# Transformer layer with differential paged attention, mLSTM heads and feed-forward blocks

A Trainium2 kernel in Tile, and a series of changes to it. Each change is traced through the code, then its result is given.

The kernel runs a mixing stage and feed-forward blocks on the residual X, with projections on TensorE as products of F32R high and low parts. In mix, run issues one projection half at a time and then calls side.step(), which resumes the running generators of every queue once, at most the queue's width of them, in the order in which they were added. Those generators hold the attention blocks, the mLSTM heads, the mLSTM sample heads and the paged sample attention, so their VectorE, ScalarE and GpSimd work lies between the projection matmuls. Tiles come from pools in which one tag shares bufs slots: hd for per-head keys and values, wk and pg for working tiles, and three PSUM pools, of which aux has three slots. Tile derives the semaphores from the accesses, and a tile waits at its first write for a slot of its tag.

## The inputs

The reference program's inputs, by name, type and shape:

~~~text
x_prompt: float32 [1, 512, 1024]
x_sample: float32 [8, 4, 1024]
cache_k: float32 [1, 40, 128, 4, 128]
cache_v: float32 [1, 40, 128, 4, 128]
state_C: float32 [1, 8, 4, 128, 128]
state_n: float32 [1, 8, 4, 128]
state_m: float32 [1, 8, 4]
page_table: int32 [8, 4]
rel_bias: float32 [32, 4]
norm_gains: float32 [1, 6, 1024]
ffn_w_gate: float32 [1, 2, 1024, 2816]
ffn_w_up: float32 [1, 2, 1024, 2816]
ffn_w_down: float32 [1, 2, 2816, 1024]
w_in: float32 [1, 1024, 3592]
b_gates: float32 [1, 2, 4]
lam_q: float32 [1, 2, 64]
lam_k: float32 [1, 2, 64]
attn_norm: float32 [1, 128]
mlstm_norm: float32 [1, 128]
w_out: float32 [1, 1024, 1024]
~~~

## The kernel

This version passes the check below. Parts that the changes do not touch are left out, as marked.

~~~python
import math
from contextlib import ExitStack
import numpy as np
import concourse.bass as bass
import concourse.tile as tile
from concourse import mybir
from concourse.bass import IndirectOffsetOnAxis
F32 = mybir.dt.float32
F32R = mybir.dt.float32r
I32 = mybir.dt.int32
AF = mybir.ActivationFunctionType
ALU = mybir.AluOpType
AX = mybir.AxisListType
PSUM = bass.MemoryType.PSUM
D = 1024
SEQ = 512
NB = 8
NT = 4
NS = NB * NT
T = SEQ + NS
HA = 288
HB = T - HA
BLOCKS = (((0, 128), (128, 128), (256, 32)), ((288, 128), (416, 128)))
PAST = 512
PAGE = 128
NPG = PAST // PAGE
H = 4
DH = 128
DQ = 64
FFN = 2816
KT = D // 128
KF = FFN // 128
LATE = 10
WK = 4
A_STEPS = 5
KEPT = 3
TAIL = 3
SETUP = "t00 t01 t02 t03 t04 h00 h01 a00 h02 a01 t05 h03 a02 t06 t07 w00 m04 h04 w04 w10 d03 h05 a05 m14 h06 w14 d04 a06 h07 a07 t10 t11 m04 t12 m14 w20 w24 h10 d10 m21 t13 h11 d11 m21 t14 h12 d12 m21 t15 h13 d13 m21 t16 h14 d14 m21 t17 h15 d15 m21 h16 d16 m21 h17 d17 m21 s01"
MLX = 1
NQ = 2
GSTEP = 2
AHEAD = 3
NBK = 32
MAXD = 128
EPS = 1e-6
NEG = -1.0e30
LAM0 = 0.8 - 0.6 * math.exp(-0.3 * 0)
def _bucket(n):
    n = np.maximum(n, 0)
    me = NBK // 2
    ratio = np.maximum(n, me).astype(np.float32) / np.float32(me)
    large = me + (np.log(ratio).astype(np.float32) / np.float32(math.log(MAXD / me))
                  * np.float32(NBK - me)).astype(np.int32)
    return np.where(n < me, n, np.minimum(large, NBK - 1))
class _Pack:
    def __init__(self):
        self.cols = {}
        self.parts = []
        self.w = 0
    def add(self, name, a):
        a = np.asarray(a, np.float32)
        self.cols[name] = (self.w, a.shape[0], a.shape[1])
        self.parts.append((self.w, a))
        self.w += a.shape[1]
    def array(self):
        out = np.zeros((128, self.w), np.float32)
        for o, a in self.parts:
            out[:a.shape[0], o:o + a.shape[1]] = a
        return out
def _constants():
    P = np.arange(128)
# ... lines 72 to 99 left out
    su.add("rstm", np.tile(s[None, :] % NT != 0, (H, 1)))
    su.add("rsta", np.tile(np.where(s[None, :] % NT == 0, NEG, 0.0), (H, 1)))
# ... lines 102 to 109 left out
class _Side:
    def __init__(self):
        self.queues = {}
        self.active = {}
        self.width = {}
    def queue(self, name, width):
        self.queues[name] = []
        self.active[name] = []
        self.width[name] = width
    def add(self, name, gen):
        self.queues[name].append(gen)
# ... lines 121 to 128 left out
    def drain_queue(self, name):
        while self.queues[name] or self.active[name]:
            self.step()
    def drain(self):
        while any(self.queues.values()) or any(self.active.values()):
            self.step()
def _take(gen, n):
    for _ in range(n):
        next(gen)
def _run(*gens):
    while gens:
        gens = [g for g in gens if next(g, StopIteration) is not StopIteration]
class _Builder:
    def __init__(self, tc, ins, outs, ctx):
        self.tc = tc
        self.nc = tc.nc
        self.i = ins
        self.o = outs
        self.ctx = ctx
        self.cb, self.cm, self.cs = _constants()
    def cols(self, half):
        return slice(0, HA) if half == 0 else slice(HA, T)
    def hw(self, half):
        return HA if half == 0 else HB
    def load_raw(self, src, cols):
        nk = src.shape[1]
        t = self.raw.tile([128, 8, 256], F32, name="raw")
        self.nc.sync.dma_start(out=t[:, 0:nk, 0:cols], in_=src)
        return t
# ... lines 158 to 168 left out
    def w_tiles(self, pool=None):
        return [(pool or self.wt).tile([128, WK, 128], F32R, name=name) for name in ("wh", "wl")]
# ... lines 171 to 179 left out
    def mmh(self, ps, w, hs, half):
        hh, hl = hs[half][:2]
        return self.mm3(ps, w, lambda k: hh[:, k, :], lambda k: hl[:, k, :], 0, True, KT)
    def acc_tile(self, half):
        return self.acc.tile([128, 512], F32, name="acc")[:, 0:self.hw(half)]
    def smp_tile(self, half):
        return self.smp.tile([128, 512], F32, name="smp")[:, 0:self.hw(half)]
    def ps_tile(self):
        return self.aux.tile([128, 512], F32, name="aux")
    def table(self):
        self.tc.keep_in_program_order(self.nc.scalar.preload_act_table_set("natural_log_exp_and_others"))
    def rstd_act(self, src, dim, out):
        nc = self.nc
        n = out.shape[0]
        nc.scalar.activation(out=out, in_=src, func=AF.Ln, scale=1.0 / dim, bias=self.eps[0:n, 0:1])
        nc.scalar.activation(out=out, in_=out, func=AF.Exp, scale=-0.5)
    def rstd(self, ss, n, out):
        ps = self.ps_tile()
        self.nc.tensor.matmul(ps[:, 0:n], lhsT=self.ones, rhs=ss, start=True, stop=True)
        self.rstd_act(ps[:, 0:n], D, out)
    def h_tiles(self, half):
        n = self.hw(half)
        return [self.h8.tile([128, KT, HA], F32R, name="h8")[:, :, 0:n] for _ in range(2)]
    def h_high(self, half, k, gi, hh, xk=None):
        xk = self.X[:, k, self.cols(half)] if xk is None else xk
        self.nc.scalar.activation(out=hh[:, k, :], in_=xk, func=AF.Copy, scale=self.gain[:, gi * KT + k:gi * KT + k + 1])
    def h_low(self, half, k, gi, hh, hl, xk=None):
        xk = self.X[:, k, self.cols(half)] if xk is None else xk
        self.nc.vector.scalar_tensor_tensor(out=hl[:, k, :], in0=xk, scalar=self.gain[:, gi * KT + k:gi * KT + k + 1],
                                            in1=hh[:, k, :].bitcast(F32), op0=ALU.mult, op1=ALU.subtract)
    def h_sums(self, hs, half):
        nc = self.nc
        n = self.hw(half)
        ss = self.tmp.tile([128, HA], F32, name="ssp%d" % half, bufs=1)[:, 0:n]
        for k in range(KT):
            sq = ss if k == 0 else self.tmp.tile([128, HA], F32, name="sq", bufs=3)[:, 0:n]
# ... lines 216 to 220 left out
    def rs(self, hs, half):
        hh, hl, ss, r = hs[half]
        if r is None:
            r = self.rp.tile([128, HA], F32, name="r%d" % half)[:, 0:self.hw(half)]
            self.rstd(ss, self.hw(half), r)
            hs[half] = (hh, hl, ss, r)
        return r
    def post_tiles(self, pool, name):
        self.yt = [pool.tile([128, KT, HA], F32, name=name)[:, :, 0:self.hw(half)] for half in range(2)]
        self.ssp = [self.tmp.tile([128, HA], F32, name="ssp%d" % half, bufs=1)[:, 0:self.hw(half)] for half in range(2)]
    def post_evac(self, ps, m, half, gi, first, hold=False):
# ... lines 232 to 234 left out
        sq = ss if first else self.tmp.tile([128, HA], F32, name="sqe")[:, 0:self.hw(half)]
# ... lines 236 to 240 left out
    def bridge_rstd(self, half):
        r = self.tmp.tile([128, HA], F32, name="rpost", bufs=1)[:, 0:self.hw(half)]
        self.rstd(self.ssp[half], self.hw(half), r)
        return r
# ... lines 245 to 265 left out
    def ffn_views(self, li):
        return [self.i[n][0, li].rearrange("(k p) m -> p k m", p=128)
                for n in ("ffn_w_gate", "ffn_w_up", "ffn_w_down")]
    def ffn_first(self, li, between=None):
        raws = [self.raw.tile([128, 8, 256], F32, name="raw") for _ in range(2)]
# ... lines 271 to 291 left out
    def u_tiles(self, li, ctx):
        up = ctx.enter_context(self.tc.tile_pool(name="u%d" % li, bufs=1))
        fp = ctx.enter_context(self.tc.tile_pool(name="ft%d" % li, bufs=2))
        return up.tile([128, KF, T], F32R, name="uh%d" % li), self.u_rows(up, li, 0, KF - LATE), fp
    def u_rows(self, pool, li, m0, m1):
        t = pool.tile([128, m1 - m0, T], F32R, name="ul%d_%d" % (li, m0))
        return [t[:, m, :] for m in range(m1 - m0)]
    def ffn(self, li, hs, ws, gpost, finish, before=None, u=None, lead=None, done=None):
# ... lines 300 to 302 left out
        def weight():
            return ready.pop(0) if ready else next(gen)
        with ExitStack() as ctx:
            uh, ul, fp = u or self.u_tiles(li, ctx)
            sgs = {}
            def gate_out(pg, m, half, early=False):
                n = self.hw(half)
                sg = fp.tile([128, HA], F32, name="sg", bufs=3)[:, 0:n]
                nc.vector.tensor_tensor(out=sg, in0=pg, in1=self.rs(hs, half), op=ALU.mult)
                if early:
                    t = self.tmp.tile([128, HA], F32, name="sqe")[:, 0:n]
# ... lines 314 to 320 left out
            def upper_out(pu, m, half):
                sl = self.cols(half)
                sg = sgs.pop((m, half))
                uu = fp.tile([128, HA], F32, name="uu", bufs=1)[:, 0:self.hw(half)]
# ... lines 325 to 328 left out
            def gate(m, half, w):
                pg = self.acc_tile(half)
                _run(self.mmh(pg, w, hs, half))
                gate_out(pg, m, half)
            def upper(m, half, w):
                pu = self.acc_tile(half)
                _run(self.mmh(pu, w, hs, half))
                upper_out(pu, m, half)
# ... lines 337 to 366 left out
            ul.extend(self.u_rows(ctx.enter_context(self.tc.tile_pool(name="ul%d" % li, bufs=1)), li, KF - LATE, KF))
# ... lines 368 to 375 left out
            def tiles(m):
                cs = slice(m * 128, m * 128 + 128)
                ra = self.raw.tile([128, 16, 128], F32, name="raw")
                nc.sync.dma_start(out=ra, in_=wd[:, 0:16, cs])
                rb = self.raw.tile([128, 16, 128], F32, name="raw")
                nc.sync.dma_start(out=rb[:, 0:6, :], in_=wd[:, 16:22, cs])
                for k0, nk in groups:
                    yield k0, self.split(ra[:, k0:] if k0 < 16 else rb[:, k0 - 16:], nk, 0)
            def product(m, halves, ws, hold=False):
                ps = [self.acc_tile(half) for half in halves]
                for k0, w in ws:
# ... lines 387 to 420 left out
    def memory(self):
        nc, tc, ec = self.nc, self.tc, self.ctx.enter_context
        self.per = ec(tc.tile_pool(name="per", bufs=1))
        self.h8 = ec(tc.tile_pool(name="h8", bufs=4))
        self.raw = ec(tc.tile_pool(name="raw", bufs=2))
        self.wt = ec(tc.tile_pool(name="wt", bufs=24 // WK))
        self.tmp = ec(tc.tile_pool(name="tmp", bufs=2))
        self.rp = ec(tc.tile_pool(name="rp", bufs=1))
        self.acc = ec(tc.tile_pool(name="accp", bufs=3, space=PSUM))
        self.aux = ec(tc.tile_pool(name="auxp", bufs=3, space=PSUM))
        self.smp = ec(tc.tile_pool(name="smpp", bufs=2, space=PSUM))
        per = self.per
        self.X = per.tile([128, KT, T], F32, name="X")
        self.base = per.tile([128, self.cb.w], F32, name="base")
        self.ident = self.base[:, 0:128]
        self.gain = per.tile([128, 48], F32, name="gain")
        self.ones = per.tile([128, 128], F32, name="ones")
        nc.vector.memset(self.ones, 1.0)
        self.eps = per.tile([128, 1], F32, name="eps")
        nc.vector.memset(self.eps, EPS)
    def setup(self):
# ... lines 442 to 447 left out
        early = self.tc.tile_pool(name="early", bufs=1)
        pool = early.__enter__()
        xt = pool.tile([128, 5, D], F32, name="xt")
        gt = pool.tile([48, 128], F32, name="gt")
# ... lines 452 to 457 left out
        def second():
            for b, (t0, n) in enumerate(BLOCKS[1]):
                n0 = min(t0 + n, SEQ) - t0
                nc.sync.dma_start(out=xt[0:n0, 3 + b, :], in_=xp[t0:t0 + n0, :])
            nc.sync.dma_start(out=xt[n0:n0 + NS, 4, :], in_=xs)
# ... lines 463 to 478 left out
        def parts(half, k):
            hh, hl = hs[half][:2]
            self.h_high(half, k, 0, hh, xps[half, k])
            self.h_low(half, k, 0, hh, hl, xps[half, k])
        def copy(half, k, f):
            f(out=self.X[:, k, self.cols(half)], in_=xps.pop((half, k)))
        def sums(*halves):
            _run(*(self.h_sums(hs, half) for half in halves))
# ... lines 487 to 489 left out
        def split(a, k0):
            w[a].extend(self.split(first[a % 2][:, k0:], WK, a // 2 * 128))
        def step(a, n):
            _take(products[a], n)
# ... lines 494 to 518 left out
    def mix_consts(self, mp, gk):
        nc = self.nc
        i = self.i
        self.mc = mp.tile([128, self.cm.w], F32, name="mixc")
        nc.sync.dma_start(out=self.mc, in_=i["c_mix"])
        w = self.cs.cols["oh"][0]
        sc = gk.tile([128, w], F32, name="setupc")
        nc.sync.dma_start(out=sc, in_=i["c_setup"][:, 0:w])
        lq = gk.tile([2, 2, DQ], F32, name="lq")
        nc.gpsimd.dma_start(out=lq[:, 0, :], in_=i["lam_q"][0])
        nc.gpsimd.dma_start(out=lq[:, 1, :], in_=i["lam_k"][0])
        self.hg = mp.tile([128, 2], F32, name="hg")
        nc.gpsimd.dma_start(out=self.hg[:, 0:1], in_=i["attn_norm"].rearrange("o d -> d o"))
        nc.gpsimd.dma_start(out=self.hg[:, 1:2], in_=i["mlstm_norm"].rearrange("o d -> d o"))
        pt = gk.tile([128, NB * NPG], I32, name="pt")
# ... lines 534 to 536 left out
        def mcv(name):
            o, r, w = self.cm.cols[name]
            return self.mc[0:r, o:o + w]
        def scv(name):
            o, r, w = self.cs.cols[name]
            return sc[0:r, o:o + w]
        self.mcv, self.scv = mcv, scv
        rows = gk.tile([128, 2], I32, name="rows")
        nc.vector.tensor_copy(out=rows, in_=scv("rows"))
        self.strip = mp.tile([128, H, 256], F32, name="strip")
# ... lines 547 to 549 left out
        self.sbias = mp.tile([128, 256], F32, name="sbias")
# ... lines 551 to 553 left out
        lp = gk.tile([2, DQ], F32, name="lp")
        le = gk.tile([2, 1], F32, name="le")
# ... lines 556 to 561 left out
        self.nlam = mp.tile([128, 1], F32, name="nlam")
        nc.vector.tensor_scalar(out=self.nlam, in0=ps[:, 0:1], scalar1=-1.0, scalar2=-LAM0, op0=ALU.mult, op1=ALU.add)
        self.lamsel = mp.tile([128, 1], F32, name="lamsel")
# ... lines 565 to 567 left out
        ptf = gk.tile([128, NB * NPG], F32, name="ptf")
        nc.vector.tensor_copy(out=ptf, in_=pt)
        nc.vector.tensor_scalar(out=ptf, in0=ptf, scalar1=float(PAGE), scalar2=mcv("pcol"), op0=ALU.mult, op1=ALU.add)
        self.idx = mp.tile([128, NB * NPG], I32, name="idx")
        nc.vector.tensor_copy(out=self.idx, in_=ptf)
    def bias_new(self, mp):
        self.sbnew = mp.tile([128, 2, NS], F32, name="sbnew")
        nm = self.mcv("newmask").rearrange("p (g b t) -> p g b t", g=2, b=NB)
        for g in range(2):
            self.nc.vector.tensor_tensor(out=self.sbnew[:, g, :].rearrange("p (b t) -> p b t", b=NB), in0=nm[:, g],
                                         in1=self.sbias[:, 128:128 + NT].unsqueeze(1).to_broadcast([128, NB, NT]), op=ALU.add)
        yield
    def gate_weights(self):
        nc = self.nc
        win = self.i["w_in"][0].rearrange("(k p) m -> p k m", p=128)
        raw = self.rp.tile([128, 8, 8], F32, name="raw_gates")
        nc.sync.dma_start(out=raw, in_=win[:, :, 28 * 128:28 * 128 + 8])
        w = []
        for k0 in range(0, KT, WK):
            wh = self.wt.tile([128, WK, 128], F32R, name="wh")
# ... lines 588 to 605 left out
    def gates(self, mp, gk, ig, lf):
# ... lines 607 to 609 left out
        bg = gk.tile([H, 2], F32, name="bg")
        nc.gpsimd.dma_start(out=bg, in_=i["b_gates"][0].rearrange("a h -> h a"))
        m0 = gk.tile([H, NB], F32, name="m0")
# ... lines 613 to 615 left out
        e = gk.tile([H, T], F32, name="e")
# ... lines 617 to 621 left out
        m = gk.tile([H, T], F32, name="m")
# ... lines 623 to 625 left out
        S = slice(SEQ, T)
# ... lines 627 to 629 left out
        d0 = gk.tile([H, NS], F32, name="d0")
        d1 = gk.tile([H, NS], F32, name="d1")
# ... lines 632 to 634 left out
        t8 = gk.tile([H, NB], F32, name="t8")
# ... lines 636 to 639 left out
        ml = gk.tile([H, NB], F32, name="ml")
        nc.vector.tensor_copy(out=ml, in_=m[:, S].rearrange("h (b t) -> h b t", b=NB)[:, :, NT - 1])
        nc.gpsimd.dma_start(out=self.o["m_sample"][0].rearrange("b h -> h b"), in_=ml)
        row_r = gk.tile([H, T], F32, name="row_r")
        w = gk.tile([H, T], F32, name="row_w")
# ... lines 645 to 654 left out
        ce = gk.tile([36, T], F32, name="ce")
# ... lines 656 to 658 left out
        self.rw = mp.tile([36, 2, SEQ], F32R, name="rw")
# ... lines 660 to 664 left out
        self.sel36 = mp.tile([36, H, 128], F32R, name="sel36")
# ... lines 666 to 673 left out
        self.ccol = mp.tile([128, 4, H], F32, name="ccol")
        nc.vector.tensor_copy(out=self.ccol, in_=pv[:, :, 0:H])
        self.ecol = mp.tile([128, 4, H], F32, name="ecol")
        nc.vector.tensor_copy(out=self.ecol, in_=pv[:, :, 32:32 + H])
        cs = gk.tile([NS, H], F32, name="ccols")
        nc.vector.tensor_copy(out=cs, in_=ps[0:NS, 144:144 + H])
        ex = gk.tile([H, 3, H, NS], F32, name="ex")
        dl = self.scv("delta").rearrange("a (h t) -> a h t", h=H)
        es = gk.tile([H, NS], F32, name="es")
# ... lines 683 to 689 left out
        self.sw = mp.tile([128, H, NS], F32, name="sw")
        nc.vector.tensor_copy(out=self.sw, in_=ps[:, 128:256].rearrange("p (h t) -> p h t", h=H))
        self.ecs = mp.tile([128, 1], F32, name="ecs")
        nc.vector.tensor_copy(out=self.ecs, in_=ps[:, 256:257])
        ds = mp.tile([NS, H, NS], F32, name="ds")
# ... lines 695 to 699 left out
        wl_ = gk.tile([NS, H, NS], F32, name="wlast")
        nc.vector.tensor_tensor(out=wl_, in0=ds, in1=self.scv("lastm").unsqueeze(1).to_broadcast([NS, H, NS]), op=ALU.mult)
        self.wss = mp.tile([NS, H], F32, name="wss")
        nc.vector.tensor_reduce(out=self.wss, in_=wl_, axis=AX.X, op=ALU.add)
        nst = gk.tile([NS, 128], F32, name="nst")
# ... lines 705 to 707 left out
        self.ncol = mp.tile([128, NS], F32, name="ncol")
        nc.vector.tensor_copy(out=self.ncol, in_=ps[:, 0:NS])
    def w_in_tile(self, mt):
        win = self.i["w_in"][0].rearrange("(k p) m -> p k m", p=128)
        return self.split(self.load_raw(win[:, :, mt * 128:mt * 128 + 128], 128), KT, 0)
    def proj_half(self, w, hs, dst, half, scale):
        ps = self.acc_tile(half)
        _run(self.mmh(ps, w, hs, half))
        self.proj_out(ps, hs, dst, half, scale)
# ... lines 717 to 723 left out
    def proj_to(self, w, hs, dst, scale):
        for half in range(2):
            self.proj_half(w, hs, dst, half, scale)
            yield
    def tok_major(self, src, dst):
        nc = self.nc
        ps = self.ps_tile()
        for b in range(4):
            nc.tensor.transpose(ps[:, b * 128:b * 128 + 128], src[:, b * 128:b * 128 + 128], self.ident)
        nc.scalar.copy(out=dst, in_=ps.rearrange("p (b d) -> p b d", b=4))
    def head_out(self, y, rows, which):
        nc = self.nc
        ps = self.ps_tile()
        nc.tensor.transpose(ps[:, 0:128], y, self.ident)
        nc.vector.tensor_scalar(out=rows, in0=ps[:, 0:128], scalar1=self.hg[:, which:which + 1], scalar2=None, op0=ALU.mult)
    def attn_head(self, h, k, v, side):
        nc = self.nc
        hd = self.hd
        kt = hd.tile([128, 4, 128], F32, name="kt")
        vt = hd.tile([128, 4, 132], F32, name="vt")
        for qb in range(4):
            side.add("attn", self.attn_block(h, qb, self.X[:, 4 + h, :], k, vt))
        self.tok_major(v, vt[:, :, 0:128])
        nc.gpsimd.dma_start(out=self.o["v_prompt"][0, 0].rearrange("(b p) h d -> p b h d", p=128)[:, :, h, :],
                            in_=vt[:, :, 0:128])
        yield
        self.tok_major(k, kt)
        nc.gpsimd.dma_start(out=self.o["k_prompt"][0, 0].rearrange("(b p) h d -> p b h d", p=128)[:, :, h, :], in_=kt)
        nc.vector.tensor_copy(out=self.kas[:, h, :], in_=k[:, SEQ:T])
        nc.vector.tensor_copy(out=self.vas[:, h, :], in_=v[:, SEQ:T])
        self.new_keys += 1
    def qz_diag(self, c, h):
        a = self.qz[c * 64:c * 64 + 64, 0, h, 4 * c:4 * c + 4]
        return bass.AP(tensor=a.tensor, offset=a.offset, ap=[a.ap[0], [4 * H * 32, 2], [H * 32 + 8, 4], [1, NT]])
    def attn_block(self, h, qb, q, k, vt):
        nc = self.nc
        wk = self.wk
        n = (qb + 1) * 128
        P = []
        z = wk.tile([128, 6], F32, name="z", bufs=6)
        for c in range(2):
            ps = self.ps_tile()
            nc.tensor.matmul(ps[:, 0:n], lhsT=q[c * 64:c * 64 + 64, qb * 128:qb * 128 + 128],
                             rhs=k[c * 64:c * 64 + 64, 0:n], start=True, stop=True)
            L = wk.tile([128, 512], F32, name="L", bufs=5)
            f = max(n - 256, 0)
            strip = self.strip[:, h, :]
            if f:
                nc.vector.tensor_tensor_reduce(L[:, 0:f], ps[:, 0:f], strip[:, 0:1].to_broadcast([128, f]), 1.0, -3.0e38,
                                               ALU.add, ALU.max, z[:, 4 + c:5 + c])
            nc.vector.tensor_tensor_reduce(L[:, f:n], ps[:, f:n], strip[:, 256 - n + f:256], 1.0,
                                           z[:, 4 + c:5 + c] if f else -3.0e38, ALU.add, ALU.max, z[:, c:c + 1])
            nc.vector.tensor_scalar_mul(z[:, c:c + 1], z[:, c:c + 1], -1.0)
            nc.scalar.activation(out=L[:, 0:n], in_=L[:, 0:n], func=AF.Exp, bias=z[:, c:c + 1],
                                 accum_out=z[:, 2 + c:3 + c])
            P.append(L)
        nc.vector.reciprocal(out=z[:, 2:4], in_=z[:, 2:4])
        nc.vector.tensor_tensor(out=z[:, 3:4], in0=z[:, 3:4], in1=self.nlam, op=ALU.mult)
        nc.vector.tensor_scalar(out=P[1][:, 0:n], in0=P[1][:, 0:n], scalar1=z[:, 3:4], scalar2=None, op0=ALU.mult)
        nc.vector.scalar_tensor_tensor(out=P[0][:, 0:n], in0=P[0][:, 0:n], scalar=z[:, 2:3], in1=P[1][:, 0:n],
                                       op0=ALU.mult, op1=ALU.add)
        yield
        yield
        ps = self.ps_tile()
        for kb in range(qb + 1):
            nc.tensor.transpose(ps[:, kb * 128:kb * 128 + 128], P[0][:, kb * 128:kb * 128 + 128], self.ident)
        aT = wk.tile([128, 512], F32, name="aT", bufs=2)
        nc.scalar.copy(out=aT[:, 0:n], in_=ps[:, 0:n])
        yield
        po = self.ps_tile()
        for kb in range(qb + 1):
            nc.tensor.matmul(po[:, 0:128], lhsT=aT[:, kb * 128:kb * 128 + 128], rhs=vt[:, kb, 0:128],
                             start=kb == 0, stop=kb == qb)
        y = wk.tile([128, 128], F32, name="y", bufs=3)
        nc.scalar.activation(out=y, in_=po[:, 0:128], func=AF.Square, accum_out=z[:, 4:5])
        self.rstd_act(z[:, 4:5], DH, z[:, 4:5])
        nc.vector.tensor_scalar(out=y, in0=po[:, 0:128], scalar1=z[:, 4:5], scalar2=None, op0=ALU.mult)
        yield
        self.head_out(y, self.X[:, h, qb * 128:qb * 128 + 128], 0)
    def attn_samples(self):
        nc = self.nc
        wk = self.wk
        caches = [self.i[n][0].rearrange("n p h d -> (n p) (h d)") for n in ("cache_k", "cache_v")]
        def page(which, b, pg):
            t = self.pg.tile([128, 512], F32, name="pgin", bufs=7)
            nc.gpsimd.indirect_dma_start(out=t[:, 0:512], out_offset=None, in_=caches[which],
                                         in_offset=IndirectOffsetOnAxis(ap=self.idx[:, b * NPG + pg:b * NPG + pg + 1], axis=0))
            return t[:, 0:512]
        vtok = self.mp.tile([NS, H, 128], F32, name="vas_tok")
        todo = [(g, 2 * p + e, j) for g in range(2) for p in range(NPG // 2) for j in range(4) for e in range(2)]
        ahead = [page(0, 4 * g + j, pg) for g, pg, j in todo[:AHEAD]]
        dm = self.mcv("dmask")
        for g in range(2):
            lg = self.smp.tile([128, 512], F32, name="smp")
            last = None
            def scores(p, j, kT):
                for h in range(H):
                    nc.tensor.matmul(lg[32 * h:32 * h + 32, p * 256:p * 256 + 256], lhsT=self.qz[:, 4 * g + j, h, :],
                                     rhs=kT[:, h, :], start=j == 0, stop=j == 3, tile_position=(0, 32 * h))
            for p in range(NPG // 2):
                for j in range(4):
                    kT = self.pg.tile([128, H, 256], F32, name="pgT", bufs=2)
                    for e in range(2):
# ... lines 827 to 830 left out
                        ps = self.smp.tile([128, 512], F32, name="smp")
# ... lines 832 to 841 left out
            if g == 0:
                while self.new_keys < H:
                    yield
                for src, dst, name in ((self.vas, vtok, "v_sample"), (self.kas, None, "k_sample")):
                    ps = self.smp.tile([128, 512], F32, name="smp")
                    for h in range(H):
                        nc.tensor.transpose(ps[0:NS, h * 128:h * 128 + 128], src[:, h, :], self.ident)
                    if dst is None:
                        dst = self.pg.tile([128, H, 256], F32, name="pgT", bufs=2)[0:NS, :, 0:128]
# ... lines 851 to 853 left out
            Ls = self.pg.tile([128, PAST + NS], F32, name="Ls", bufs=1)
            z = wk.tile([128, 6], F32, name="z", bufs=6)
# ... lines 856 to 859 left out
            ln = self.smp.tile([128, 512], F32, name="smp")
# ... lines 861 to 870 left out
            s2 = self.pg.tile([128, 128], F32, name="s2", bufs=1)
            nc.vector.tensor_scalar(out=s2, in0=self.mcv("sel2"), scalar1=z[:, 2:3], scalar2=None, op0=ALU.mult)
            yield
            ps = self.smp.tile([128, 512], F32, name="smp")
# ... lines 875 to 877 left out
            aT = self.pg.tile([128, 512], F32, name="saT", bufs=1)
            nc.scalar.copy(out=aT, in_=ps)
            ps2 = self.smp.tile([128, 512], F32, name="smp")
            nc.tensor.matmul(ps2[0:NS, 0:128], lhsT=Ls[:, PAST:PAST + NS], rhs=s2, start=True, stop=True)
            an = self.pg.tile([NS, 128], F32, name="san", bufs=1)
            nc.scalar.copy(out=an, in_=ps2[0:NS, 0:128])
            yield
            po = self.smp.tile([128, 512], F32, name="smp")
# ... lines 886 to 897 left out
            y = wk.tile([128, 128], F32, name="y", bufs=3)
# ... lines 899 to 902 left out
            y2 = wk.tile([128, 128], F32, name="y", bufs=3)
# ... lines 904 to 907 left out
            ps = self.smp.tile([128, 512], F32, name="smp")
            nc.tensor.transpose(ps[:, 0:128], y, self.ident)
            src = ps[:, 0:128].rearrange("p (j x) -> p j x", j=4)[:, :, 0:16].rearrange("p j (h t) -> p h j t", h=H)
            dst = self.X[:, 0:H, SEQ + 16 * g:SEQ + 16 * g + 16].rearrange("p h (j t) -> p h j t", j=4)
            nc.vector.tensor_scalar(out=dst, in0=src, scalar1=self.hg[:, 0:1], scalar2=None, op0=ALU.mult)
            yield
    def ml_norm(self, num, den, e, n, z):
# ... lines 915 to 918 left out
        y = self.wk.tile([128, 128], F32, name="y", bufs=3)
# ... lines 920 to 923 left out
    def ml_head(self, h, q, k, v):
        nc = self.nc
        hd, wk = self.hd, self.wk
        kt = hd.tile([128, 4, 128], F32, name="kt")
        vt = hd.tile([128, 4, 132], F32, name="vt")
        nc.vector.memset(vt[:, :, 128:130], 1.0)
        br = self.ps_tile()
        nc.tensor.matmul(br, lhsT=self.sel36[:, h, :], rhs=self.rw[:, 0, :], start=True, stop=True)
        E = wk.tile([128, 512], F32, name="L", bufs=5).rearrange("p (c t) -> p c t", c=4)
        nc.vector.tensor_tensor(out=E, in0=br.rearrange("p (c t) -> p c t", c=4),
                                in1=self.mcv("tri").unsqueeze(1).to_broadcast([128, 4, 128]), op=ALU.add)
        for c in range(4):
            nc.scalar.activation(out=E[:, c, :], in_=E[:, c, :], func=AF.Exp, bias=self.ccol[:, c, h:h + 1])
        self.tok_major(k, kt)
        yield
        bw = self.ps_tile()
        nc.tensor.matmul(bw, lhsT=self.sel36[:, h, :], rhs=self.rw[:, 1, :], start=True, stop=True)
        qw = wk.tile([128, 512], F32, name="L", bufs=5)
        nc.vector.tensor_tensor(out=qw[:, 128:512], in0=q[:, 128:512], in1=bw[:, 128:512], op=ALU.mult)
        fw = wk.tile([128, 4], F32, name="fw")
        nc.vector.tensor_copy(out=fw, in_=bw.rearrange("p (c t) -> p c t", c=4)[:, :, 127])
        self.tok_major(v, vt[:, :, 0:128])
        yield
        ps = self.ps_tile()
        for c in range(4):
            s = slice(c * 128, c * 128 + 128)
            nc.tensor.matmul(ps[:, s], lhsT=k[:, s], rhs=q[:, s], start=True, stop=True)
        for c in range(4):
            nc.vector.tensor_scalar(out=kt[:, c, :], in0=kt[:, c, :], scalar1=E[:, c, 127:128], scalar2=None, op0=ALU.mult)
# ... lines 953 to 955 left out
        C = None
        last = None
        for c in range(4):
            s = slice(c * 128, c * 128 + 128)
            kv = self.ps_tile()
            nc.tensor.matmul(kv[:, 0:130], lhsT=kt[:, c, :], rhs=vt[:, c, 0:130], start=True, stop=True)
            Cn = wk.tile([128, 132], F32, name="C")
            if c == 0:
                nc.vector.tensor_copy(out=Cn[:, 0:130], in_=kv[:, 0:130])
            else:
                nc.vector.scalar_tensor_tensor(out=Cn[:, 0:130], in0=C[:, 0:130], scalar=fw[:, c:c + 1], in1=kv[:, 0:130],
                                               op0=ALU.mult, op1=ALU.add)
            num = self.ps_tile()
            nc.tensor.matmul(num[:, 0:130], lhsT=pt[:, c, :], rhs=vt[:, c, 0:130], start=True, stop=c == 0)
            if c:
                nc.tensor.matmul(num[:, 0:130], lhsT=qw[:, s], rhs=C[:, 0:130], start=False, stop=True)
            z = wk.tile([128, 6], F32, name="z", bufs=6)
            y = self.ml_norm(num[:, 0:128], num[:, 128:129], self.ecol[:, c, h:h + 1], 128, z)
# ... lines 974 to 976 left out
            C = Cn
# ... lines 978 to 981 left out
        if h == H - 1:
            ps = self.ps_tile()
            nc.tensor.transpose(ps[0:H, 0:128], self.nnew[:, NS:NS + H], self.ident)
            nst = wk.tile([128, 128], F32, name="y", bufs=3)[0:H, :]
            nc.vector.tensor_copy(out=nst, in_=ps[0:H, 0:128])
            nc.gpsimd.dma_start(out=self.o["n_prompt"][0, 0], in_=nst)
    def ml_state(self):
        nc = self.nc
        sC = self.i["state_C"][0]
        for h in range(H):
            for q2 in range(2):
                C = self.pg.tile([128, 4, 132], F32, name="cs", bufs=2)
                nc.gpsimd.dma_start(out=C[:, :, 0:128], in_=sC[4 * q2:4 * q2 + 4, h].rearrange("b d e -> d b e"))
                nc.gpsimd.tensor_copy(out=C[:, :, 128:130],
                                      in_=self.ncol[:, 16 * q2:16 * q2 + 16].rearrange("p (b h) -> p b h", h=H)[:, :, h:h + 1].to_broadcast([128, 4, 2]))
                yield C
    def ml_sample_head(self, h):
        nc = self.nc
        wk = self.wk
        maskb = self.mcv("maskb")
        oC = self.o["C_sample"][0]
        ahead = [next(self.states), next(self.states)]
        ps = self.ps_tile()
        for a in range(2):
            nc.tensor.transpose(ps[0:NS, a * 128:a * 128 + 128], self.sm[:, 1 + a, h, :], self.ident)
        nc.tensor.matmul(ps[0:NS, 256:256 + NS], lhsT=self.sm[:, 1, h, :], rhs=self.sm[:, 0, h, :], start=True, stop=True)
        ks = wk.tile([NS, 128], F32, name="ks", bufs=1)
        nc.vector.tensor_scalar(out=ks, in0=ps[0:NS, 0:128], scalar1=self.wss[:, h:h + 1], scalar2=None, op0=ALU.mult)
        vs = wk.tile([NS, 132], F32, name="vs", bufs=1)
        nc.vector.memset(vs[:, 128:130], 1.0)
        nc.vector.tensor_copy(out=vs[:, 0:128], in_=ps[0:NS, 128:256])
        b0, b1, b2 = (slice(a * NS, a * NS + NS) for a in range(3))
        kr = wk.tile([3 * NS, 128], F32R, name="kr", bufs=1)
        for b in (b0, b2):
            nc.scalar.copy(out=kr[b], in_=ks)
        nc.vector.tensor_tensor(out=kr[b1], in0=ks, in1=kr[b0].bitcast(F32), op=ALU.subtract)
        vr = wk.tile([3 * NS, 128], F32R, name="vr", bufs=1)
        for b in (b0, b1):
            nc.scalar.copy(out=vr[b], in_=vs[:, 0:128])
        nc.vector.tensor_tensor(out=vr[b2], in0=vs[:, 0:128], in1=vr[b0].bitcast(F32), op=ALU.subtract)
        p = wk.tile([NS, NS], F32, name="ps")
        nc.vector.tensor_tensor(out=p, in0=ps[0:NS, 256:256 + NS], in1=self.ds[:, h, :], op=ALU.mult)
# ... lines 1024 to 1028 left out
        ns = self.ps_tile()
        nc.tensor.matmul(ns[0:NS, 0:130], lhsT=p, rhs=vs[:, 0:130], start=True, stop=False)
        for q2 in range(2):
            C = ahead[q2]
            for bb in range(4):
                b = 4 * q2 + bb
                nc.tensor.matmul(ns[0:NS, 0:130], lhsT=self.qwm[:, b, :], rhs=C[:, bb, 0:130], start=False, stop=b == NB - 1)
        nc.scalar.copy(out=self.nsb[32 * h:32 * h + 32, 0:130], in_=ns[0:NS, 0:130])
        yield
        for q2 in range(2):
            C = ahead[q2]
            vb = self.pg.tile([3 * NS, 4, 128], F32R, name="vb", bufs=1)
            nc.vector.tensor_tensor(out=vb, in0=vr.bitcast(F32).unsqueeze(1).to_broadcast([3 * NS, 4, 128]),
                                    in1=maskb[:, 4 * q2:4 * q2 + 4].unsqueeze(2).to_broadcast([3 * NS, 4, 128]), op=ALU.mult)
            yield
            kv = self.ps_tile()
            nc.tensor.matmul(kv, lhsT=kr, rhs=vb, start=True, stop=True)
            for bb in range(4):
                b = 4 * q2 + bb
# ... lines 1048 to 1050 left out
        ps = self.ps_tile()
        nc.tensor.matmul(ps[:, 0:NB], lhsT=ks, rhs=maskb[0:NS], start=True, stop=True)
        n3 = self.nnew[:, 0:NS].rearrange("p (b h) -> p b h", h=H)[:, :, h]
        nc.vector.tensor_tensor(out=n3, in0=self.ncol[:, 0:NS].rearrange("p (b h) -> p b h", h=H)[:, :, h], in1=w[:, :, NT - 1], op=ALU.mult)
        nc.vector.tensor_tensor(out=n3, in0=n3, in1=ps[:, 0:NB], op=ALU.add)
        yield
    def ml_sample_end(self):
        nc = self.nc
        z = self.wk.tile([128, 6], F32, name="z", bufs=6)
# ... lines 1060 to 1062 left out
        nc.tensor.transpose(ps[:, 0:128], y, self.ident)
        nc.vector.tensor_scalar(out=self.X[:, H:2 * H, SEQ:T], in0=ps[:, 0:128].rearrange("p (h t) -> p h t", h=H),
                                scalar1=self.hg[:, 1:2], scalar2=None, op0=ALU.mult)
        nc.tensor.transpose(ps[0:NS, 128:256], self.nnew[:, 0:NS], self.ident)
        nst = self.wk.tile([128, 128], F32, name="y", bufs=3)[0:NS, :]
# ... lines 1068 to 1087 left out
    def mix(self, hs, ws, gpost, finish, before):
        nc, tc = self.nc, self.tc
        gen, ready = ws
        def weight():
            return ready.pop(0) if ready else next(gen)
        xd = tc.dram_tile([128, KT, T], F32, name="x_keep")
        def keep(half):
            nc.gpsimd.dma_start(out=xd[:, :, self.cols(half)], in_=self.X[:, :, self.cols(half)])
        keep(0)
        side = _Side()
        side.queue("prep", 1)
        side.queue("attn", 3)
        side.queue("ml", 1)
        side.queue("mls", 1)
        side.queue("smp", 1)
        with ExitStack() as ctx:
            ec = ctx.enter_context
            mp = self.mp = ec(tc.tile_pool(name="mixp", bufs=1))
            hdp = tc.tile_pool(name="hd", bufs=2, side="right")
            self.hd = hdp.__enter__()
            gkp = tc.tile_pool(name="gk", bufs=1)
            def project(*jobs):
                for dst, scale in jobs:
                    yield from self.proj_to(weight(), hs, dst, scale)
            def tile_of(name):
                return self.hd.tile([128, T], F32, name=name)
            def run(g, steps=1, marks=()):
                for _ in g:
                    with ExitStack() as after:
                        for ins in marks:
                            after.enter_context(tc.issue_after(ins))
                        for _ in range(steps):
                            side.step()
            aq = [self.X[:, 4 + h, :] for h in range(H)]
            asc, msc = DQ ** -0.5, DH ** -0.5
            with gkp as gk:
                side.add("prep", self.mix_consts(mp, gk))
                side.step()
                ig = gk.tile([H, T], F32, name="ig")
                lf = gk.tile([H, T], F32, name="lf")
                k, v = tile_of("k"), tile_of("v")
                w = [weight() for _ in range(3)]
                def gate_rows(ps, half):
                    r, sl = self.rs(hs, half), self.cols(half)
                    low = self.tmp.tile([128, HA], F32, name="sqe")[0:36, 0:self.hw(half)]
                    nc.scalar.copy(out=low, in_=ps[64:100])
                    nc.vector.tensor_tensor(out=low, in0=ps[0:36], in1=low, op=ALU.add)
                    nc.vector.tensor_tensor(out=ig[:, sl], in0=low[0:4], in1=r[0:4, :], op=ALU.mult)
                    nc.vector.tensor_tensor(out=lf[:, sl], in0=low[32:36], in1=r[32:36, :], op=ALU.mult)
                for half in range(2):
                    ps = [self.acc_tile(half)]
                    if half:
                        ps += [self.acc_tile(half), self.ps_tile()[:, 0:HB]]
                    else:
                        ps += [self.smp_tile(half), self.smp_tile(half)]
                    products = [f(p, x, hs, half) for f, p, x in zip((self.mm_gates, self.mmh, self.mmh), ps, w)]
                    if half:
                        _run(*products)
                    else:
                        _run(products[0])
                        next(before)
# ... lines 1149 to 1152 left out
                    for p, dst, scale in ((ps[1], aq[0], asc), (ps[2], k, None)):
                        mark = self.proj_out(p, hs, dst, half, scale)
                side.add("prep", self.gates(mp, gk, ig, lf))
                side.add("prep", self.bias_new(mp))
                run(project((v, None), *((aq[h], asc) for h in range(1, 1 + NQ))), GSTEP, (self.last_mm, mark.ins))
                side.drain()
            self.wk = ec(tc.tile_pool(name="wk", bufs=2))
            self.pg = ec(tc.tile_pool(name="pg", bufs=2))
            self.qz = mp.tile([128, NB, H, 32], F32, name="qz")
            nc.gpsimd.memset(self.qz, 0.0)
            self.kas = mp.tile([128, H, NS], F32, name="kas")
            self.vas = mp.tile([128, H, NS], F32, name="vas")
            self.sm = mp.tile([128, 3, H, NS], F32, name="sm")
            self.qwm = mp.tile([128, NB, NS], F32, name="qwm")
            nc.gpsimd.memset(self.qwm, 0.0)
            self.nsb = mp.tile([128, 132], F32, name="nsb")
            self.nnew = mp.tile([128, NS + H], F32, name="nnew")
            self.states = self.ml_state()
            self.new_keys = 0
            side.add("prep", self.attn_head(0, k, v, side))
            run(project(*((aq[h], asc) for h in range(1 + NQ, H))))
            for h in range(H):
                for c in range(2):
                    nc.gpsimd.tensor_copy(
                        out=self.qz_diag(c, h),
                        in_=aq[h][c * 64:c * 64 + 64, SEQ:T].rearrange("p (g j t) -> p g j t", g=2, j=4))
            side.add("smp", self.attn_samples())
            for h in range(1, H):
                k, v = tile_of("k"), tile_of("v")
                run(project((k, None), (v, None)))
                side.add("prep", self.attn_head(h, k, v, side))
            for h in range(H):
                qkv = [tile_of(n) for n in "qkv"]
                run(project(*zip(qkv, (None, msc, None))))
                side.add("ml", self.ml_head(h, *qkv))
                for a, src in enumerate(qkv):
                    nc.vector.tensor_copy(out=self.sm[:, a, h, :], in_=src[:, SEQ:T])
                side.add("mls", self.ml_sample_head(h))
            side.add("mls", self.ml_sample_end())
            og = []
            ogs = mp.tile([128, H, NS], F32, name="ogs")
            for h in range(H):
                w = weight()
                og.append(tile_of("qkvq"[h]))
                for half in range(2):
                    self.out_gate(w, hs, half, og[h])
                    side.step()
                    for _ in range(MLX):
                        side.step("ml")
                nc.gpsimd.tensor_copy(out=ogs[:, h, :], in_=og[h][:, SEQ:T])
            for q in ("ml", "prep", "attn"):
                side.drain_queue(q)
            def gated(c0, c1):
                for h in range(H):
                    y = self.X[:, H + h, c0:c1]
                    nc.vector.tensor_tensor(out=y, in0=y, in1=og[h][:, c0:c1], op=ALU.mult)
# ... lines 1209 to 1211 left out
            yp = tc.tile_pool(name="y8", bufs=2, side="right")
# ... lines 1213 to 1222 left out
            def tiles(last, pool):
                for m in range(last):
                    if m % 2 == 0:
                        raw = self.load_raw(wo[:, :, m * 128:m * 128 + 256], 256)
                    yield m, self.split(raw, KT, m % 2 * 128, pool)
            gen = tiles(KT, None)
            ws = [next(gen) for _ in range(KEPT)]
            def mat(i, m, w, half):
                if i == 3:
                    nc.scalar.dma_start(out=self.X[:, :, self.cols(half)], in_=xd[:, :, self.cols(half)])
                ps = self.acc_tile(half)
                _run(self.mmh(ps, w, ms, half))
                self.post_evac(ps, m, half, gpost, i == 0)
# ... lines 1236 to 1246 left out
        with tc.tile_pool(name="wt2", bufs=(KT - KEPT) * KT // WK) as pool:
# ... lines 1248 to 1253 left out
        def rest():
            next(finish)
            yp.__exit__(None, None, None)
            yield
        return rest()
    def final(self):
# ... lines 1260 to 1262 left out
        xt = [self.h8.tile([128, 2, D], F32, name="h8") for _ in range(2)]
        xs = self.per.tile([NS, D], F32, name="xs_tok")
        blocks = [[(t0, n, x) for (t0, n), x in zip(BLOCKS[half], (xt[half][:, 0, :], xt[half][:, 1, :], xs))]
                  for half in range(2)]
        def plain(t0, n, x, kk):
            ps = self.ps_tile()
            for k in range(4):
                nc.tensor.transpose(ps[0:n, k * 128:k * 128 + 128], self.X[:, kk * 4 + k, t0:t0 + n], self.ident)
            nc.scalar.copy(out=x[:, kk * 512:kk * 512 + 512], in_=ps[0:n, :])
        def before():
            for t0, n, x in blocks[1]:
                for kk in range(2):
                    plain(t0, n, x, kk)
        late = KT - TAIL
        tps = {}
        def turn(half, i, kk, ks):
            t0, n, _ = blocks[half][i]
            c0 = t0 - half * HA
            if (half, i, kk) not in tps:
                tps[half, i, kk] = self.ps_tile() if half and i else self.smp.tile([128, 512], F32, name="smp")
# ... lines 1283 to 1295 left out
        def sums(half, i, ss, out, start, stop):
            t0, n, _ = blocks[half][i]
            c0 = t0 - half * HA
            nc.tensor.matmul(out, lhsT=ss[:, c0:c0 + n], rhs=self.ones[:, 0:1], start=start, stop=stop)
# ... lines 1300 to 1314 left out
        ps = self.acc.tile([128, 512], F32, name="acc")
        rt = self.tmp.tile([128, 3], F32, name="rt")
# ... lines 1317 to 1338 left out
_INS = ['x_prompt', 'x_sample', 'cache_k', 'cache_v', 'state_C', 'state_n', 'state_m', 'page_table', 'rel_bias',
        'norm_gains', 'ffn_w_gate', 'ffn_w_up', 'ffn_w_down', 'w_in', 'b_gates', 'lam_q', 'lam_k', 'attn_norm',
        'mlstm_norm', 'w_out']
_OUTS = [('y_prompt', (1, SEQ, D)), ('y_sample', (NB, NT, D)),
# ... lines 1343 to 1346 left out
def kernel(**inputs):
# ... lines 1348 to 1354 left out
    for name, a in data.items():
        arrays[f"in_{name}_dram"] = a
        ins[name] = nc.dram_tensor(f"in_{name}_dram", a.shape, mybir.dt.from_np(a.dtype), kind="ExternalInput").ap()
    for i, (name, shape) in enumerate(_OUTS):
        outs[name] = nc.dram_tensor(f"out_{i}_dram", shape, F32, kind="ExternalOutput").ap()
# ... lines 1360 to 1365 left out
~~~

## The check

Each version is built for the chip and then run in the instruction-level simulator with its race detector on. The run must end, and the outputs must be finite and agree with the reference within bounds. A version can fail by a data race (a PSUM bank conflict among them), a semaphore race, a deadlock, NaN or inf, wrong values, a read of memory that it has not written, or a refusal by the build. The simulator fills memory that was never written with NaN and refuses most reads of bytes that still belong to an earlier tile. Tile gives a tile its slot at its first write; tiles of one tag take their slots in the order in which the code first writes them, while other ready work may be reordered; a deadlock over slots is found when the kernel is built.

## Change 1, to the kernel above

This one passes the check and is taken as given; a later change starts from it.

~~~diff
--- before.py
+++ after.py
@@ -755,6 +755,23 @@
     def qz_diag(self, c, h):
         a = self.qz[c * 64:c * 64 + 64, 0, h, 4 * c:4 * c + 4]
         return bass.AP(tensor=a.tensor, offset=a.offset, ap=[a.ap[0], [4 * H * 32, 2], [H * 32 + 8, 4], [1, NT]])
+    def comp(self, c):
+        return slice(c * 64, c * 64 + 64), slice(64 - c * 64, 128 - c * 64)
+    def key_parts(self, k):
+        nc = self.nc
+        self.ks = [self.pg.tile([128, 528], F32R, name="cs", bufs=2)[:, 0:SEQ] for _ in range(2)]
+        for c, kc in enumerate(self.ks):
+            own, other = self.comp(c)
+            nc.scalar.copy(out=kc[own], in_=k[own, 0:SEQ])
+            nc.vector.tensor_tensor(out=kc[other], in0=k[own, 0:SEQ], in1=kc[own].bitcast(F32), op=ALU.subtract)
+    def query_parts(self, q):
+        nc = self.nc
+        self.qt = qt = self.pg.tile([128, 4, 128], F32R, name="vb", bufs=1)
+        for c in range(2):
+            own, other = self.comp(c)
+            for rows in (own, other):
+                nc.scalar.copy(out=qt[rows, c, :], in_=q[own])
+            nc.vector.tensor_tensor(out=qt[own, 2, :], in0=q[own], in1=qt[own, c, :].bitcast(F32), op=ALU.subtract)
     def attn_block(self, h, qb, q, k, vt):
         nc = self.nc
         wk = self.wk
@@ -777,6 +794,11 @@
             nc.scalar.activation(out=L[:, 0:n], in_=L[:, 0:n], func=AF.Exp, bias=z[:, c:c + 1],
                                  accum_out=z[:, 2 + c:3 + c])
             P.append(L)
+        self.blocks_left -= 1
+        if qb == 0:
+            self.key_parts(k)
+        if qb < 3:
+            self.query_parts(q[:, n:n + 128])
         nc.vector.reciprocal(out=z[:, 2:4], in_=z[:, 2:4])
         nc.vector.tensor_tensor(out=z[:, 3:4], in0=z[:, 3:4], in1=self.nlam, op=ALU.mult)
         nc.vector.tensor_scalar(out=P[1][:, 0:n], in0=P[1][:, 0:n], scalar1=z[:, 3:4], scalar2=None, op0=ALU.mult)
@@ -1000,6 +1022,8 @@
         wk = self.wk
         maskb = self.mcv("maskb")
         oC = self.o["C_sample"][0]
+        while self.blocks_left:
+            yield
         ahead = [next(self.states), next(self.states)]
         ps = self.ps_tile()
         for a in range(2):
@@ -1037,7 +1061,7 @@
         yield
         for q2 in range(2):
             C = ahead[q2]
-            vb = self.pg.tile([3 * NS, 4, 128], F32R, name="vb", bufs=1)
+            vb = self.pg.tile([128, 4, 128], F32R, name="vb", bufs=1)[0:3 * NS]
             nc.vector.tensor_tensor(out=vb, in0=vr.bitcast(F32).unsqueeze(1).to_broadcast([3 * NS, 4, 128]),
                                     in1=maskb[:, 4 * q2:4 * q2 + 4].unsqueeze(2).to_broadcast([3 * NS, 4, 128]), op=ALU.mult)
             yield
@@ -1096,7 +1120,7 @@
         keep(0)
         side = _Side()
         side.queue("prep", 1)
-        side.queue("attn", 3)
+        side.queue("attn", 4)
         side.queue("ml", 1)
         side.queue("mls", 1)
         side.queue("smp", 1)
@@ -1169,6 +1193,7 @@
             self.nnew = mp.tile([128, NS + H], F32, name="nnew")
             self.states = self.ml_state()
             self.new_keys = 0
+            self.blocks_left = 4 * H
             side.add("prep", self.attn_head(0, k, v, side))
             run(project(*((aq[h], asc) for h in range(1 + NQ, H))))
             for h in range(H):
~~~

## Change 2, on top of change 1

~~~diff
--- before.py
+++ after.py
@@ -780,8 +780,12 @@
         z = wk.tile([128, 6], F32, name="z", bufs=6)
         for c in range(2):
             ps = self.ps_tile()
-            nc.tensor.matmul(ps[:, 0:n], lhsT=q[c * 64:c * 64 + 64, qb * 128:qb * 128 + 128],
-                             rhs=k[c * 64:c * 64 + 64, 0:n], start=True, stop=True)
+            own, other = self.comp(c)
+            if qb == 0:
+                nc.tensor.matmul(ps[:, 0:n], lhsT=q[own, 0:128], rhs=k[own, 0:n], start=True, stop=True)
+            else:
+                nc.tensor.matmul(ps[:, 0:n], lhsT=self.qt[:, c, :], rhs=self.ks[c][:, 0:n], start=True, stop=False)
+                nc.tensor.matmul(ps[:, 0:n], lhsT=self.qt[own, 2, :], rhs=self.ks[c][own, 0:n], start=False, stop=True)
             L = wk.tile([128, 512], F32, name="L", bufs=5)
             f = max(n - 256, 0)
             strip = self.strip[:, h, :]
@@ -1022,8 +1026,6 @@
         wk = self.wk
         maskb = self.mcv("maskb")
         oC = self.o["C_sample"][0]
-        while self.blocks_left:
-            yield
         ahead = [next(self.states), next(self.states)]
         ps = self.ps_tile()
         for a in range(2):
@@ -1061,7 +1063,7 @@
         yield
         for q2 in range(2):
             C = ahead[q2]
-            vb = self.pg.tile([128, 4, 128], F32R, name="vb", bufs=1)[0:3 * NS]
+            vb = self.pg.tile([3 * NS, 4, 128], F32R, name="vb", bufs=1)
             nc.vector.tensor_tensor(out=vb, in0=vr.bitcast(F32).unsqueeze(1).to_broadcast([3 * NS, 4, 128]),
                                     in1=maskb[:, 4 * q2:4 * q2 + 4].unsqueeze(2).to_broadcast([3 * NS, 4, 128]), op=ALU.mult)
             yield
~~~

The change makes attn_block read self.qt and self.ks in its score matmuls, removes the blocks_left wait from ml_sample_head, and restores the 96-partition vb tile. Two things are to be checked: whether each block reads the self.qt and self.ks written for its own head and qb, and whether ml_sample_head's "cs" and "vb" tiles can get slots without waiting on blocks that wait on them.

attn_head adds its four blocks in order of qb, and at width 4 their first parts run in that order in one step. Block 0 scores from `q[own, 0:128]` and k, then key_parts binds self.ks and query_parts binds self.qt for columns 128:256. Block 1 reads these and binds columns 256:384; block 2 reads those and binds 384:512; block 3 binds nothing. The next head's block 0 rebinds them after block 3's matmuls are coded. A new tile in "vb" or "cs" therefore waits only for readers earlier in the code. The first matmul sums high query times high key on own rows and times low key on the other rows; the second adds low query times high key.

attn_head starts in steps 1, 7, 11 and 15. Four blocks of five parts each put the heads' scores in steps 1, 7, 12 and 17. ml_sample_head is first added after 2 + 12 + 6 = 20 steps, so its "cs" and "vb" writes wait for matmuls already coded. Its 96-partition vb has the same 2048 bytes per partition.

Verdict: it passes the check.

Result: the version passed the check.

## Change 3, to the kernel above

~~~diff
--- before.py
+++ after.py
@@ -741,8 +741,13 @@
         hd = self.hd
         kt = hd.tile([128, 4, 128], F32, name="kt")
         vt = hd.tile([128, 4, 132], F32, name="vt")
+        ks = [self.pg.tile([128, 4, 132], F32R, name="cs", bufs=2).rearrange("p a b -> p (a b)")[:, 0:SEQ] for _ in range(2)]
+        for c, kc in enumerate(ks):
+            own, other = self.comp(c)
+            nc.scalar.copy(out=kc[own], in_=k[own, 0:SEQ])
+            nc.vector.tensor_tensor(out=kc[other], in0=k[own, 0:SEQ], in1=kc[own].bitcast(F32), op=ALU.subtract)
         for qb in range(4):
-            side.add("attn", self.attn_block(h, qb, self.X[:, 4 + h, :], k, vt))
+            side.add("attn", self.attn_block(h, qb, self.X[:, 4 + h, qb * 128:qb * 128 + 128], k, ks, vt))
         self.tok_major(v, vt[:, :, 0:128])
         nc.gpsimd.dma_start(out=self.o["v_prompt"][0, 0].rearrange("(b p) h d -> p b h d", p=128)[:, :, h, :],
                             in_=vt[:, :, 0:128])
@@ -755,16 +760,29 @@
     def qz_diag(self, c, h):
         a = self.qz[c * 64:c * 64 + 64, 0, h, 4 * c:4 * c + 4]
         return bass.AP(tensor=a.tensor, offset=a.offset, ap=[a.ap[0], [4 * H * 32, 2], [H * 32 + 8, 4], [1, NT]])
-    def attn_block(self, h, qb, q, k, vt):
+    def comp(self, c):
+        return slice(c * 64, c * 64 + 64), slice(64 - c * 64, 128 - c * 64)
+    def attn_block(self, h, qb, q, k, ks, vt):
         nc = self.nc
         wk = self.wk
         n = (qb + 1) * 128
         P = []
+        if qb:
+            qt = self.pg.tile([128, 4, 128], F32R, name="vb", bufs=1)
+            for c in range(2):
+                own, other = self.comp(c)
+                for rows in (own, other):
+                    nc.scalar.copy(out=qt[rows, c, :], in_=q[own])
+                nc.vector.tensor_tensor(out=qt[own, 2, :], in0=q[own], in1=qt[own, c, :].bitcast(F32), op=ALU.subtract)
         z = wk.tile([128, 6], F32, name="z", bufs=6)
         for c in range(2):
             ps = self.ps_tile()
-            nc.tensor.matmul(ps[:, 0:n], lhsT=q[c * 64:c * 64 + 64, qb * 128:qb * 128 + 128],
-                             rhs=k[c * 64:c * 64 + 64, 0:n], start=True, stop=True)
+            own, other = self.comp(c)
+            if qb == 0:
+                nc.tensor.matmul(ps[:, 0:n], lhsT=q[own], rhs=k[own, 0:n], start=True, stop=True)
+            else:
+                nc.tensor.matmul(ps[:, 0:n], lhsT=qt[:, c, :], rhs=ks[c][:, 0:n], start=True, stop=False)
+                nc.tensor.matmul(ps[:, 0:n], lhsT=qt[own, 2, :], rhs=ks[c][own, 0:n], start=False, stop=True)
             L = wk.tile([128, 512], F32, name="L", bufs=5)
             f = max(n - 256, 0)
             strip = self.strip[:, h, :]
@@ -1037,7 +1055,7 @@
         yield
         for q2 in range(2):
             C = ahead[q2]
-            vb = self.pg.tile([3 * NS, 4, 128], F32R, name="vb", bufs=1)
+            vb = self.pg.tile([128, 4, 128], F32R, name="vb", bufs=1)[0:3 * NS]
             nc.vector.tensor_tensor(out=vb, in0=vr.bitcast(F32).unsqueeze(1).to_broadcast([3 * NS, 4, 128]),
                                     in1=maskb[:, 4 * q2:4 * q2 + 4].unsqueeze(2).to_broadcast([3 * NS, 4, 128]), op=ALU.mult)
             yield
~~~

The change splits keys into F32R "cs" tiles in attn_head and queries into a "vb" tile in attn_block, and uses them for scores where qb is above 0. Two things are to be checked: whether the first writes of "vb" and "cs" by attention and ml_sample_head form no cyclic wait, and whether the two score matmuls sum the intended high and low products over the right partitions.

run steps the side queues after each projection half: 2 steps, then 12 for heads 1 to 3, then 6, so ml_sample_head(0) starts in step 21. attn_block has five parts and the attn queue is 3 wide. Fifteen blocks precede block (3, 3), three at a time, so it starts no earlier than step 26.

In between, ml_sample_head's two C tiles need both "cs" slots, which head 3's two ks keep until block (3, 3) has scored. ns takes an aux slot with its p product and then needs C. Each kv takes another for the update of `C = ahead[q2]`, and the second vb keeps the only "vb" slot until the second kv is written. Three printed yields lie between ml_sample_head's start and that kv, so it is coded before step 26; aux tiles are first written in code order, so block (3, 3)'s scores follow it. Once it is written, ns and two kv hold all three aux slots; until it is written, qt has no "vb". C waits for the block and the block for C.

The products themselves are right: own and other rows give high and low keys, and `start=False` adds low query times high key.

Verdict: it deadlocks.

Result: the version deadlocked.

~~~text
DeadlockException: Deadlock detected!
Tile h8_9035 (needed by I-9037, InstTensorCopy from kernel.py::1238) is waiting for a slot of tag 'h8' (without tag= or offset=, a tile's tag is its name) of pool 'h8' (bufs=4); all of that tag's slots are held by h8_4514, h8_4515, h8_4821, h8_4822.
Tile cs_6949 (needed by I-6950, InstDMACopy from kernel.py::1012) is waiting for a slot of tag 'cs' (without tag= or offset=, a tile's tag is its name) of pool 'pg' (bufs=2); all of that tag's slots are held by cs_6460, cs_6461.
Tile vt_7600 (needed by I-7601, InstMemset from kernel.py::947) is waiting for a slot of tag 'vt' (without tag= or offset=, a tile's tag is its name) of pool 'hd' (bufs=2); all of that tag's slots are held by vt_6459, vt_6933.
[cut]
~~~

## Change 4, to the kernel above

~~~diff
--- before.py
+++ after.py
@@ -741,8 +741,13 @@
         hd = self.hd
         kt = hd.tile([128, 4, 128], F32, name="kt")
         vt = hd.tile([128, 4, 132], F32, name="vt")
+        ks = [self.pg.tile([128, 4, 132], F32R, name="cs", bufs=2).rearrange("p a b -> p (a b)")[:, 0:SEQ] for _ in range(2)]
+        for c, kc in enumerate(ks):
+            own, other = self.comp(c)
+            nc.scalar.copy(out=kc[own], in_=k[own, 0:SEQ])
+            nc.vector.tensor_tensor(out=kc[other], in0=k[own, 0:SEQ], in1=kc[own].bitcast(F32), op=ALU.subtract)
         for qb in range(4):
-            side.add("attn", self.attn_block(h, qb, self.X[:, 4 + h, :], k, vt))
+            side.add("attn", self.attn_block(h, qb, self.X[:, 4 + h, qb * 128:qb * 128 + 128], k, ks, vt))
         self.tok_major(v, vt[:, :, 0:128])
         nc.gpsimd.dma_start(out=self.o["v_prompt"][0, 0].rearrange("(b p) h d -> p b h d", p=128)[:, :, h, :],
                             in_=vt[:, :, 0:128])
@@ -755,16 +760,29 @@
     def qz_diag(self, c, h):
         a = self.qz[c * 64:c * 64 + 64, 0, h, 4 * c:4 * c + 4]
         return bass.AP(tensor=a.tensor, offset=a.offset, ap=[a.ap[0], [4 * H * 32, 2], [H * 32 + 8, 4], [1, NT]])
-    def attn_block(self, h, qb, q, k, vt):
+    def comp(self, c):
+        return slice(c * 64, c * 64 + 64), slice(64 - c * 64, 128 - c * 64)
+    def attn_block(self, h, qb, q, k, ks, vt):
         nc = self.nc
         wk = self.wk
         n = (qb + 1) * 128
         P = []
+        if qb:
+            qt = self.pg.tile([128, 4, 128], F32R, name="vb", bufs=1)
+            for c in range(2):
+                own, other = self.comp(c)
+                for rows in (own, other):
+                    nc.scalar.copy(out=qt[rows, c, :], in_=q[own])
+                nc.vector.tensor_tensor(out=qt[own, 2, :], in0=q[own], in1=qt[own, c, :].bitcast(F32), op=ALU.subtract)
         z = wk.tile([128, 6], F32, name="z", bufs=6)
         for c in range(2):
             ps = self.ps_tile()
-            nc.tensor.matmul(ps[:, 0:n], lhsT=q[c * 64:c * 64 + 64, qb * 128:qb * 128 + 128],
-                             rhs=k[c * 64:c * 64 + 64, 0:n], start=True, stop=True)
+            own, other = self.comp(c)
+            if qb == 0:
+                nc.tensor.matmul(ps[:, 0:n], lhsT=q[own], rhs=k[own, 0:n], start=True, stop=True)
+            else:
+                nc.tensor.matmul(ps[:, 0:n], lhsT=qt[:, c, :], rhs=ks[c][:, 0:n], start=True, stop=False)
+                nc.tensor.matmul(ps[:, 0:n], lhsT=qt[own, 2, :], rhs=ks[c][own, 0:n], start=False, stop=True)
             L = wk.tile([128, 512], F32, name="L", bufs=5)
             f = max(n - 256, 0)
             strip = self.strip[:, h, :]
@@ -1037,7 +1055,7 @@
         yield
         for q2 in range(2):
             C = ahead[q2]
-            vb = self.pg.tile([3 * NS, 4, 128], F32R, name="vb", bufs=1)
+            vb = self.pg.tile([128, 4, 128], F32R, name="vb", bufs=1)[0:3 * NS]
             nc.vector.tensor_tensor(out=vb, in0=vr.bitcast(F32).unsqueeze(1).to_broadcast([3 * NS, 4, 128]),
                                     in1=maskb[:, 4 * q2:4 * q2 + 4].unsqueeze(2).to_broadcast([3 * NS, 4, 128]), op=ALU.mult)
             yield
@@ -1096,7 +1114,7 @@
         keep(0)
         side = _Side()
         side.queue("prep", 1)
-        side.queue("attn", 3)
+        side.queue("attn", 4)
         side.queue("ml", 1)
         side.queue("mls", 1)
         side.queue("smp", 1)
@@ -1169,6 +1187,7 @@
             self.nnew = mp.tile([128, NS + H], F32, name="nnew")
             self.states = self.ml_state()
             self.new_keys = 0
+            self.blocks_left = 4 * H
             side.add("prep", self.attn_head(0, k, v, side))
             run(project(*((aq[h], asc) for h in range(1 + NQ, H))))
             for h in range(H):
~~~

The change splits keys in attn_head into "cs" tiles and queries in attn_block into a "vb" tile, uses them for scores, widens the attn queue to 4, and sets blocks_left. Two things are to be checked: whether four blocks in flight can share the L, z and y slots without a cyclic wait, and whether attention's "cs" and "vb" uses end before ml_sample_head's tiles need those slots.

Each block allocates two L. P[1] is done once it is folded into P[0] in the same part; P[0] lives until the transposes two parts later. Four blocks hold four P[0] and share the fifth slot, which makes bufs=5. Four z fit in six. aT has two slots, so the third and fourth block's transposes keep two aux slots, and the remaining one takes the first po, whose matmuls free an aT. y has three slots: the fourth po waits in one aux slot while the first head_out uses another and releases its y. Each wait ends.

attn_head writes ks in steps 1, 7, 11 and 15. With four blocks of five parts, the scores that read them are coded in steps 1, 7, 12 and 17. So each head's two "cs" tiles wait for matmuls of an earlier step. ml_sample_head(0) enters after 2 + 12 + 6 = 20 steps, and its C tiles wait for step 17's matmuls. qt is written and read within one part, so the single "vb" slot passes from block to block and is free before ml_sample_head's vb.

Verdict: it passes the check.

Result: the version passed the check.
